# Transformer layer: two gated FFNs around mixed neighbourhood attention and retention

A Trainium2 kernel in Tile, and a series of changes to it. Each change is traced through the code, then its result is given.

The kernel runs a gated FFN, a mixing block of neighbourhood attention and decayed retention, and a second FFN over 1024 tokens of width 1024. Each fp32 operand of a matrix product is split into a high and a low `F32R` part, and `mm3` adds three products of the parts into a PSUM bank of tag `ps`, of which there are six. `FfnIn.run` forms the FFN input products with seven Winograd products over 512-token halves, from operands that `Winograd.put` builds as `norm_T` transposes each token block. `out_proj` streams activations back from DRAM for groups of up to three token blocks, two banks per block, and `Ep` normalises, adds the residual and stores each block. Semaphores are generated from the reads and writes of each tile, and a tag's slots bound how far later work runs ahead.

## The inputs

The reference program's inputs, by name, type and shape:

~~~text
x: float32 [1, 1024, 1024]
ffn1_pre_norm: float32 [1, 1024]
ffn1_w_in: float32 [1, 1024, 5632]
ffn1_w_out: float32 [1, 2816, 1024]
ffn1_post_norm: float32 [1, 1024]
mix_pre_norm: float32 [1, 1024]
w_mix_in: float32 [1, 1024, 6656]
ret_decay_fwd: float32 [1, 4]
ret_decay_bwd: float32 [1, 4]
na_rel_bias: float32 [1, 8, 15, 31]
w_ret_out: float32 [1, 1024, 1024]
w_na_out: float32 [1, 512, 1024]
w_mix_out: float32 [1, 1024, 1024]
mix_post_norm: float32 [1, 1024]
ffn2_pre_norm: float32 [1, 1024]
ffn2_w_in: float32 [1, 1024, 5632]
ffn2_w_out: float32 [1, 2816, 1024]
ffn2_post_norm: float32 [1, 1024]
~~~

## The kernel

This version passes the check below.

~~~python
from contextlib import ExitStack
import numpy as np
import concourse.bass as bass
import concourse.tile as tile
from concourse import mybir
from concourse.masks import make_identity
from concourse._compat import with_exitstack
F32 = mybir.dt.float32
F32R = mybir.dt.float32r
AF = mybir.ActivationFunctionType
ALU = mybir.AluOpType
AX = mybir.AxisListType
PSUM = bass.MemoryType.PSUM
DRAM = bass.MemoryType.DRAM
P = 128
D = 1024
S = 1024
KT = D // P
TT = S // P
DFF = 2816
FT = DFF // P
EPS = 1e-6
RH = 4
NHP = 4
KEY_OFF = (0, 8, 24, 32)
RET_SCALE = 128 ** -0.5
class Core:
    def __init__(self, tc, const, wpool, psum, dram):
        self.tc, self.nc = tc, tc.nc
        self.const, self.wpool, self.psum, self.dram = const, wpool, psum, dram
        nc = self.nc
        self.ident = const.tile([P, P], F32, name="ident")
        make_identity(nc, self.ident)
        self.mhalf = const.tile([P, 8], F32, name="mhalf")
        nc.gpsimd.memset(self.mhalf, -0.5)
        self.small = None
    def split(self, h, l, src, scale=None):
        nc = self.nc
        hf = h.bitcast(F32)
        if scale is None:
            nc.scalar.copy(h, src)
            nc.vector.tensor_tensor(l, src, hf, ALU.subtract)
        else:
            nc.scalar.activation(h, src, AF.Copy, scale=scale)
            nc.vector.scalar_tensor_tensor(l, src, scale, hf, op0=ALU.mult, op1=ALU.subtract)
    def store(self, dst, src):
        self.nc.gpsimd.dma_start(dst, src)
    def raw(self, src, n=D):
        raw = self.wpool.tile([P, D], F32, tag="wraw", name="wraw", bufs=3)
        self.nc.sync.dma_start(raw[:, :n], src)
        return raw
    def piece(self, src):
        h = self.wpool.tile([P, 512], F32R, tag="wh", name="wh", bufs=8)
        l = self.wpool.tile([P, 512], F32R, tag="wl", name="wl", bufs=8)
        self.split(h, l, src)
        return h, l
    def load_w(self, src):
        raw = self.raw(src)
        return [self.piece(raw[:, b * 512:(b + 1) * 512]) for b in range(2)]
    def mm3(self, ps, a, b, start, stop):
        mm = self.nc.tensor.matmul
        mm(ps, a[0], b[0], start=start, stop=False)
        mm(ps, a[0], b[1], start=False, stop=False)
        mm(ps, a[1], b[0], start=False, stop=stop)
    def bank(self, tag="ps", bufs=6):
        return self.psum.tile([P, 512], F32, tag=tag, name=tag, bufs=bufs)
    def rstd(self, ms, n):
        r = self.small.tile([P, 8], F32, tag="rstd", name="rstd", bufs=4)
        self.nc.gpsimd.tensor_tensor(r[:, :n], ms, self.mhalf[:, :n], ALU.pow)
        return r
    def norm_T(self, x, gain, t, pool, put):
        nc = self.nc
        xn = pool.tile([P, D], F32, tag="tmp", name="tmp", bufs=3)
        ss = self.small.tile([P, 2], F32, tag="ss", name="ss", bufs=4)
        nc.scalar.activation(xn, x, AF.Square, scale=1.0 / 32.0, accum_out=ss[:, 0:1])
        nc.vector.tensor_scalar(ss[:, 1:2], ss[:, 0:1], EPS, None, ALU.add)
        r = self.rstd(ss[:, 1:2], 1)
        nc.vector.scalar_tensor_tensor(xn, x, r[:, 0:1], gain, op0=ALU.mult, op1=ALU.mult)
        for g in range(2):
            pt = self.bank("pt", 2)
            for j in range(4):
                k = 4 * g + j
                nc.tensor.transpose(pt[:, j * P:(j + 1) * P], xn[:, k * P:(k + 1) * P], self.ident)
            put(t, g, pt.rearrange("p (k t) -> p k t", k=4))
    def proj_T(self, w, xop, nk, bank, h):
        for k in range(nk):
            ks = slice((k % 4) * P, (k % 4 + 1) * P)
            self.mm3(bank, [p[:, ks] for p in w[k // 4]], xop(k, h), k == 0, k == nk - 1)
    def out_proj(self, nk, lhs, wload, done, groups=((0, 1, 2), (3, 4, 5), (6, 7)), tail=2, keep=0):
        kept = {}
        for gi, toks in enumerate(groups):
            banks = {t: [self.bank() for _ in range(2)] for t in toks}
            order = list(range(nk))
            if kept:
                order = order[nk - keep:] + order[:nk - keep]
            def one(t, k, a, w):
                for b in range(2):
                    self.mm3(banks[t][b], a[t], w[b], k == order[0], k == order[-1])
            def weights(k):
                w = kept[k] if k in kept else wload(k)
                if gi == len(groups) - 2 and k >= nk - keep:
                    kept[k] = w
                return w
            tl = tail if len(toks) > 1 else 0
            for k in order[:nk - tl]:
                w, a = weights(k), lhs(k, toks)
                for t in toks:
                    one(t, k, a, w)
            last = [(k, lhs(k, toks), weights(k)) for k in order[nk - tl:]]
            for t in toks:
                for k, a, w in last:
                    one(t, k, a, w)
                done(t, banks[t])
class Filler:
    def __init__(self, gen):
        self.gen, self.marks = gen, set()
    def step(self):
        m = next(self.gen, "end")
        if m == "end":
            return False
        if m is not None:
            self.marks.add(m)
        return True
    def __call__(self, n):
        for _ in range(n):
            if not self.step():
                return
    def until(self, mark):
        while mark not in self.marks:
            assert self.step()
    def drain(self):
        while self.step():
            pass
class Ep:
    def __init__(self, c, pool, post, pre, half, resid, dst, put, last=(6, 7)):
        self.c, self.pool, self.half, self.resid, self.dst, self.put, self.last = c, pool, half, resid, dst, put, last
        nc = c.nc
        self.post = pool.tile([P, D], F32, tag="gpost", name="gpost", bufs=1)
        nc.sync.dma_start(self.post, post)
        self.pre = None
        if pre is not None:
            self.pre = pool.tile([P, D], F32, tag="gpre", name="gpre", bufs=1)
            nc.sync.dma_start(self.pre, pre)
    def __call__(self, t, banks):
        c, nc = self.c, self.c.nc
        y = self.pool.tile([P, D], F32, tag="tmp", name="tmp", bufs=3)
        x = self.pool.tile([P, D], F32, tag="epx", name="epx", bufs=2)
        nc.sync.dma_start(x, self.resid(t))
        ss = c.small.tile([P, 3], F32, tag="ss3", name="ss3", bufs=4)
        f = 4.0 if self.half else 1.0
        for b in range(2):
            nc.scalar.activation(y[:, b * 512:(b + 1) * 512], banks[b], AF.Square,
                                 scale=(1.0 / 16.0 if self.half else 1.0 / 32.0), accum_out=ss[:, b:b + 1])
        nc.vector.tensor_scalar(ss[:, 2:3], ss[:, 0:1], ss[:, 1:2], f * EPS, ALU.add, ALU.add)
        r = c.rstd(ss[:, 2:3], 1)
        for b in range(2):
            bs = slice(b * 512, (b + 1) * 512)
            nc.vector.scalar_tensor_tensor(y[:, bs], banks[b], r[:, 0:1], self.post[:, bs],
                                           op0=ALU.mult, op1=ALU.mult)
        (nc.vector if t in self.last else nc.gpsimd).tensor_tensor(x, y, x, ALU.add)
        c.store(self.dst(t), x)
        if self.pre is not None:
            c.norm_T(x, self.pre, t, self.pool, self.put)
def plain_put(c, xop):
    def put(t, g, pt):
        ts = slice(t * P, (t + 1) * P)
        c.split(xop[0][g][:, :, ts], xop[1][g][:, :, ts], pt)
    return put
class Winograd:
    NAMES = ("a11", "a12", "a22", "s1", "s2", "s3", "s4")
    def __init__(self, c, pool, tmp):
        self.c, self.tmp = c, tmp
        self.op = {n: [pool.tile([P, 4, 512], F32R, name=f"{n}{q}") for q in "hl"] for n in self.NAMES}
    def part(self, n, ts):
        return [q[:, :, ts] for q in self.op[n]]
    def put(self, t, g, pt):
        c, nc = self.c, self.c.nc
        ts = slice((t % 4) * P, (t % 4 + 1) * P)
        if t < 4:
            c.split(*self.part(("a11", "a12")[g], ts), pt)
            return
        def tmp():
            return self.tmp.tile([P, 4, P], F32, tag="cmb", name="cmb", bufs=4)
        h1, l1 = [q.bitcast(F32) for q in self.part("a11", ts)]
        h2, l2 = [q.bitcast(F32) for q in self.part("a12", ts)]
        if g == 0:
            self.a21, self.s3 = tmp(), tmp()
            nc.scalar.copy(self.a21, pt)
            eng = nc.gpsimd if t < 7 else nc.vector
            eng.tensor_tensor(self.s3, h1, self.a21, ALU.subtract)
            eng.tensor_tensor(self.s3, self.s3, l1, ALU.add)
            return
        a21, s3 = self.a21, self.s3
        c.split(*self.part("a22", ts), pt)
        nc.vector.tensor_tensor(a21, pt, a21, ALU.add)
        c.split(*self.part("s3", ts), s3)
        nc.vector.tensor_tensor(s3, pt, s3, ALU.subtract)
        c.split(*self.part("s1", ts), a21)
        c.split(*self.part("s2", ts), s3)
        eng = nc.gpsimd if t < 7 else nc.vector
        eng.tensor_tensor(s3, h2, s3, ALU.subtract)
        eng.tensor_tensor(s3, s3, l2, ALU.add)
        c.split(*self.part("s4", ts), s3)
def xslice(xop):
    def f(k, h):
        s = slice(h * 512, (h + 1) * 512)
        return xop[0][k // 4][:, k % 4, s], xop[1][k // 4][:, k % 4, s]
    return f
class FfnIn:
    def __init__(self, c, w_in, x, gd, held, saved):
        self.c, self.w_in, self.x, self.gd, self.held, self.saved = c, w_in, x, gd, held, saved
        self.begun = {}
    def product(self, a, b):
        bank = self.c.bank()
        ah, al = self.x.op[a]
        b = self.c.piece(b)
        for k in range(4):
            self.c.mm3(bank, [p[:, k * P:(k + 1) * P] for p in b], (ah[:, k], al[:, k]), k == 0, k == 3)
        return bank
    def lead(self, pool):
        n = self.held + self.saved
        for i in (*range(self.held, n), *range(self.held)):
            g = self.c.raw(self.w_in[i])
            ps = [self.product("a11", g[:, :512]), self.product("a12", g[:, 512:])]
            if i >= self.held:
                sb = [pool.tile([P, 512], F32, name=f"lead{i}{n}") for n in range(2)]
                for a, b in zip(sb, ps):
                    self.c.nc.scalar.copy(a, b)
                ps = sb
            self.begun[i] = ps
    def run(self, pool):
        c, nc = self.c, self.c.nc
        tt = nc.vector.tensor_tensor
        def tmp(tag, bufs):
            return pool.tile([P, 512], F32, tag=tag, name=tag, bufs=bufs)
        for i in range(FT):
            g, u = c.raw(self.w_in[i]), c.raw(self.w_in[FT + i])
            b11, b21, b12, b22 = g[:, :512], g[:, 512:], u[:, :512], u[:, 512:]
            t1, t2, t3, t4 = (tmp(f"t{n}", 1) for n in range(1, 5))
            c1, u2, u3 = tmp("c1", 2), tmp("u2", 2), tmp("u3", 2)
            gt = pool.tile([P, S], F32, tag="gt", name="gt", bufs=2)
            g0, g1 = gt[:, :512], gt[:, 512:]
            p1 = self.begun[i][0] if i < len(self.begun) else self.product("a11", b11)
            nc.scalar.copy(c1, p1)
            tt(t1, b12, b11, ALU.subtract)
            tt(t2, b22, t1, ALU.subtract)
            p6 = self.product("s2", t2)
            tt(u2, p6, c1, ALU.add)
            p2 = self.begun[i][1] if i < len(self.begun) else self.product("a12", b21)
            tt(c1, p2, c1, ALU.add)
            nc.scalar.activation(c1, c1, AF.Silu)
            tt(t3, b22, b12, ALU.subtract)
            p7 = self.product("s3", t3)
            tt(u3, p7, u2, ALU.add)
            p5 = self.product("s1", t1)
            tt(g1, p5, u3, ALU.add)
            tt(u2, p5, u2, ALU.add)
            tt(t4, b21, t2, ALU.subtract)
            p4 = self.product("a22", t4)
            tt(u3, p4, u3, ALU.add)
            nc.scalar.activation(u3, u3, AF.Silu)
            p3 = self.product("s4", b22)
            tt(g0, p3, u2, ALU.add)
            tt(g0, c1, g0, ALU.mult)
            tt(g1, u3, g1, ALU.mult)
            c.store(self.gd[i], gt)
ZIP = (0, 4, 1, 5, 2, 6, 3, 7)
def stream(c, pool, src, order=tuple(range(TT))):
    def lhs(k, toks):
        n = len(toks) * P
        p0 = order.index(toks[0]) * P
        raw = pool.tile([P, 384], F32, tag="graw", name="graw", bufs=2)
        h = pool.tile([P, 384], F32R, tag="gh", name="gh", bufs=3)
        l = pool.tile([P, 384], F32R, tag="gl", name="gl", bufs=3)
        c.nc.sync.dma_start(raw[:, :n], src(k)[:, p0:p0 + n])
        c.split(h[:, :n], l[:, :n], raw[:, :n])
        return {t: (h[:, j * P:(j + 1) * P], l[:, j * P:(j + 1) * P]) for j, t in enumerate(toks)}
    return lhs
def na_core(c, pool, hp, d, bias, fill):
    nc = c.nc
    raw = [pool.tile([P, S], F32, tag=f"{n}raw", name=f"{n}raw", bufs=1) for n in "qk"]
    op = []
    for j, n in enumerate("qk"):
        nc.sync.dma_start(raw[j], d[f"n{n}"][hp])
        h = pool.tile([P, S], F32R, tag=f"{n}h", name=f"{n}h", bufs=1)
        l = pool.tile([P, S], F32R, tag=f"{n}l", name=f"{n}l", bufs=1)
        c.split(h, l, raw[j])
        op.append((h, l))
    (qh, ql), (kh, kl) = op
    ot = pool.tile([P, 16, 64], F32, tag="ot", name="ot", bufs=1)
    vop = {}
    def vload(cb):
        vr = pool.tile([P, 4, P], F32, tag="vraw", name="vraw", bufs=2)
        vh = pool.tile([P, 4, P], F32R, tag="vh", name="vh", bufs=2)
        vl = pool.tile([P, 4, P], F32R, tag="vl", name="vl", bufs=2)
        nc.sync.dma_start(vr, d["nvg"][cb][:, :, hp * P:(hp + 1) * P].rearrange("t p d -> p t d"))
        c.split(vh, vl, vr)
        vop[cb] = vh, vl
    def scores(rg, cb, bt):
        s = pool.tile([P, 2, 384], F32, tag="s", name="s", bufs=2)
        p = pool.tile([P, 2, 384], F32, tag="p", name="p", bufs=2)
        st = c.small.tile([P, 6], F32, tag="nast", name="nast", bufs=4)
        r0, off = 4 * rg, KEY_OFF[cb]
        qs = slice((rg * 4 + cb) * P, (rg * 4 + cb + 1) * P)
        for e in range(2):
            es = slice(64 * e, 64 * e + 64)
            bk = c.bank()[:, :384]
            bv = bk.rearrange("p (r c) -> p r c", c=32)
            def kv(t):
                return t[es].rearrange("p (r c) -> p r c", c=64)[:, r0:r0 + 12, off:off + 32]
            c.mm3(bv, (qh[es, qs], ql[es, qs]), (kv(kh), kv(kl)), True, True)
            nc.vector.tensor_tensor_reduce(s[:, e], bk, bt[:, e], scale=1.0, scalar=-3.0e38,
                                           op0=ALU.add, op1=ALU.max, accum_out=st[:, e:e + 1])
        nc.vector.tensor_scalar(st[:, 2:4], st[:, 0:2], -1.0, None, ALU.mult)
        for e in range(2):
            nc.scalar.activation(p[:, e], s[:, e], AF.Exp, bias=st[:, 2 + e:3 + e], accum_out=st[:, 4 + e:5 + e])
        rc = c.small.tile([P, 2], F32, tag="narc", name="narc", bufs=4)
        nc.vector.reciprocal(rc, st[:, 4:6])
        for e in range(2):
            nc.vector.tensor_scalar(p[:, e], p[:, e], rc[:, e:e + 1], None, ALU.mult)
        return p
    def flip(p):
        pth = pool.tile([P, 6, P], F32R, tag="pth", name="pth", bufs=2)
        ptl = pool.tile([P, 6, P], F32R, tag="ptl", name="ptl", bufs=2)
        for g in range(2):
            pt = c.bank("pt", 2)
            for j in range(3):
                i = 3 * g + j
                nc.tensor.transpose(pt[:, j * P:(j + 1) * P], p[:, i % 2, (i // 2) * P:(i // 2 + 1) * P], c.ident)
            c.split(pth[:, 3 * g:3 * g + 3], ptl[:, 3 * g:3 * g + 3],
                    pt[:, :384].rearrange("p (k t) -> p k t", k=3))
        return pth, ptl
    def values(rg, cb, pt):
        pth, ptl = pt
        po = c.bank()
        vh, vl = vop[cb]
        for k in range(3):
            c.mm3(po[:, :256].rearrange("p (e t) -> p e t", e=2), (vh[:, rg + k], vl[:, rg + k]),
                  (pth[:, 2 * k:2 * k + 2], ptl[:, 2 * k:2 * k + 2]), k == 0, k == 2)
        for e in range(2):
            es = slice(64 * e, 64 * e + 64)
            nc.scalar.copy(ot[es, 8 * rg:8 * rg + 8, 16 * cb:16 * cb + 16],
                           po[es, e * P:(e + 1) * P].rearrange("p (r c) -> p r c", c=16))
    fill(14)
    prev = None
    for var, units in ((0, ((0, 0),)), (3, ((1, 0),)), (1, ((0, 1), (0, 2))), (4, ((1, 1), (1, 2))),
                       (2, ((0, 3),)), (5, ((1, 3),))):
        bt = pool.tile([P, 2, 384], F32, tag="bt", name="bt", bufs=2)
        nc.sync.dma_start(bt, bias[hp, var])
        for rg, cb in units:
            if cb not in vop:
                vload(cb)
            p = scores(rg, cb, bt)
            fill(3)
            if prev:
                pt = flip(prev[2])
                fill(3)
                values(prev[0], prev[1], pt)
                fill(2)
            prev = rg, cb, p
    fill(4)
    pt = flip(prev[2])
    fill(3)
    values(prev[0], prev[1], pt)
    c.store(d["no"][hp], ot.rearrange("p r c -> p (r c)"))
class Decays:
    def __init__(self, c, pool, logits, tabs):
        nc = c.nc
        t = pool.tile([P, 8, 6], F32, name="dect")
        x = pool.tile([P, 8], F32, name="decx")
        nc.sync.dma_start(x, logits)
        a, e, z, w, s, lg = (t[:, :, i] for i in range(6))
        nc.vector.tensor_scalar(a, x, -1.0, None, ALU.mult)
        nc.vector.tensor_tensor(a, a, x, ALU.min)
        nc.scalar.activation(e, a, AF.Exp)
        nc.vector.tensor_scalar(w, e, 2.0, None, ALU.add)
        nc.vector.reciprocal(w, w)
        nc.vector.tensor_tensor(z, e, w, ALU.mult)
        nc.vector.tensor_tensor(w, z, z, ALU.mult)
        nc.vector.memset(s, 1.0 / 17.0)
        for n in (15, 13, 11, 9, 7, 5, 3, 1):
            nc.vector.tensor_tensor(s, s, w, ALU.mult)
            nc.vector.tensor_scalar(s, s, 1.0 / n, None, ALU.add)
        nc.vector.tensor_tensor(s, s, z, ALU.mult)
        nc.vector.tensor_scalar(lg, x, 0.0, None, ALU.min)
        nc.vector.scalar_tensor_tensor(lg, s, -2.0, lg, op0=ALU.mult, op1=ALU.add)
        self.lg = lg
        tb = pool.tile([P, 4], F32, name="dectb")
        nc.sync.dma_start(tb, tabs[:, 256:260])
        df = pool.tile([P, 2, P], F32, name="decd")
        nc.sync.dma_start(df.rearrange("p a b -> p (a b)"), tabs[:, :256])
        self.qd = pool.tile([P, 2, RH], F32, name="decq")
        self.kd = pool.tile([P, 2, RH], F32, name="deck")
        self.gc = pool.tile([P, 2, RH], F32, name="decg")
        self.dm = pool.tile([P, RH, P], F32, name="decm")
        for b in range(2):
            ls = lg[:, 4 * b:4 * b + 4]
            nc.vector.tensor_scalar(self.qd[:, b], ls, tb[:, b:b + 1], None, ALU.mult)
            nc.vector.tensor_scalar(self.kd[:, b], ls, tb[:, 2 + b:3 + b], None, ALU.mult)
            nc.vector.tensor_scalar(self.gc[:, b], ls, 128.0, None, ALU.mult)
        for h in range(RH):
            nc.vector.tensor_scalar(self.dm[:, h], df[:, 0], lg[:, h:h + 1], None, ALU.mult)
            nc.vector.scalar_tensor_tensor(self.dm[:, h], df[:, 1], lg[:, 4 + h:5 + h], self.dm[:, h],
                                           op0=ALU.mult, op1=ALU.add)
        for q in (self.qd, self.kd, self.gc, self.dm):
            nc.scalar.activation(q, q, AF.Exp)
        for q in (self.kd, self.dm):
            nc.vector.tensor_scalar(q, q, RET_SCALE, None, ALU.mult)
def ret_core(c, pool, h, d, dec, fill):
    nc = c.nc
    NC = TT
    ops = {}
    raw = {}
    for n in "qk":
        raw[n] = pool.tile([P, S], F32, tag=f"{n}raw", name=f"{n}raw", bufs=1)
        nc.sync.dma_start(raw[n], d[f"r{n}"][h])
        hh = pool.tile([P, S], F32R, tag=f"{n}h", name=f"{n}h", bufs=1)
        ll = pool.tile([P, S], F32R, tag=f"{n}l", name=f"{n}l", bufs=1)
        c.split(hh, ll, raw[n])
        ops[n] = hh, ll
    def vchunk(cc):
        vr = pool.tile([P, 256], F32, tag="vraw", name="vraw", bufs=2)
        vh = pool.tile([P, 256], F32R, tag="vh", name="vh", bufs=2)
        vl = pool.tile([P, 256], F32R, tag="vl", name="vl", bufs=2)
        nc.sync.dma_start(vr, d["rv"][cc][:, h * 256:(h + 1) * 256])
        c.split(vh, vl, vr)
        return vh, vl
    def kdec(b):
        kh = pool.tile([P, NC, P], F32R, tag="kdh", name="kdh", bufs=1)
        kl = pool.tile([P, NC, P], F32R, tag="kdl", name="kdl", bufs=1)
        for g in range(2):
            pt = c.bank("pt", 2)
            for j in range(4):
                nc.tensor.transpose(pt[:, j * P:(j + 1) * P], raw["k"][:, (4 * g + j) * P:(4 * g + j + 1) * P], c.ident)
            c.split(kh[:, 4 * g:4 * g + 4], kl[:, 4 * g:4 * g + 4],
                    pt.rearrange("p (k t) -> p k t", k=4), scale=dec.kd[:, b, h:h + 1])
        return kh, kl
    def update(b, kd, cc, v, old):
        up = c.bank()[:, :256]
        c.mm3(up, (kd[0][:, cc], kd[1][:, cc]), v, True, True)
        new = pool.tile([P, 256], F32, tag=f"st{b}", name=f"st{b}", bufs=2)
        if old is None:
            nc.scalar.copy(new, up)
        else:
            nc.vector.scalar_tensor_tensor(new, old, dec.gc[:, b, h:h + 1], up, op0=ALU.mult, op1=ALU.add)
        return new
    sbh = pool.tile([P, NC - 1, 256], F32R, tag="sbh", name="sbh", bufs=1)
    sbl = pool.tile([P, NC - 1, 256], F32R, tag="sbl", name="sbl", bufs=1)
    fill(8)
    kb = kdec(1)
    fill(4)
    st = None
    for cc in range(NC - 1, 0, -1):
        st = update(1, kb, cc, vchunk(cc), st)
        c.split(sbh[:, cc - 1], sbl[:, cc - 1], st)
        fill(2)
    kf = kdec(0)
    fill(4)
    def scores(cc):
        cs = slice(cc * P, (cc + 1) * P)
        sc = c.bank()[:, :P]
        c.mm3(sc, (ops["k"][0][:, cs], ops["k"][1][:, cs]), (ops["q"][0][:, cs], ops["q"][1][:, cs]), True, True)
        a = pool.tile([P, P], F32, tag="a", name="a", bufs=2)
        ah = pool.tile([P, P], F32R, tag="ah", name="ah", bufs=2)
        al = pool.tile([P, P], F32R, tag="al", name="al", bufs=2)
        nc.vector.tensor_tensor(a, sc, dec.dm[:, h], ALU.mult)
        c.split(ah, al, a)
        return ah, al
    def values(cc, a, st, sf):
        cs = slice(cc * P, (cc + 1) * P)
        v = vchunk(cc)
        q = ops["q"][0][:, cs], ops["q"][1][:, cs]
        cross = c.bank()
        if cc > 0:
            c.mm3(cross[:, :256], q, sf, True, True)
        if cc < NC - 1:
            c.mm3(cross[:, 256:], q, (sbh[:, cc], sbl[:, cc]), True, True)
        inner = c.bank()[:, :256]
        c.mm3(inner, a, v, True, True)
        if cc < NC - 1:
            st = update(0, kf, cc, v, st)
            sf = (pool.tile([P, 256], F32R, tag="sfh", name="sfh", bufs=2),
                  pool.tile([P, 256], F32R, tag="sfl", name="sfl", bufs=2))
            c.split(sf[0], sf[1], st)
        y = pool.tile([P, 256], F32, tag="y", name="y", bufs=2)
        yn = pool.tile([P, 256], F32, tag="yn", name="yn", bufs=2)
        if cc == 0:
            nc.scalar.activation(y, cross[:, 256:], AF.Copy, scale=dec.qd[:, 1, h:h + 1])
        else:
            nc.scalar.activation(y, cross[:, :256], AF.Copy, scale=dec.qd[:, 0, h:h + 1])
            if cc < NC - 1:
                nc.vector.scalar_tensor_tensor(y, cross[:, 256:], dec.qd[:, 1, h:h + 1], y, op0=ALU.mult, op1=ALU.add)
        nc.vector.tensor_tensor(y, inner, y, ALU.add)
        ss = c.small.tile([P, 2], F32, tag="ss", name="ss", bufs=4)
        nc.scalar.activation(yn, y, AF.Square, scale=1.0 / 16.0, accum_out=ss[:, 0:1])
        nc.vector.tensor_scalar(ss[:, 1:2], ss[:, 0:1], EPS, None, ALU.add)
        r = c.rstd(ss[:, 1:2], 1)
        nc.vector.tensor_scalar(yn, y, r[:, 0:1], None, ALU.mult)
        return yn, st, sf
    def store(cc, yn):
        cs = slice(cc * P, (cc + 1) * P)
        rg = pool.tile([P, 2, P], F32, tag="rg", name="rg", bufs=2)
        nc.sync.dma_start(rg, d["rg"][2 * h:2 * h + 2, :, cs].rearrange("k p t -> p k t"))
        pt = c.bank("pt", 2)
        for j in range(2):
            nc.tensor.transpose(pt[:, j * P:(j + 1) * P], yn[:, j * P:(j + 1) * P], c.ident)
        yt = pool.tile([P, 2, P], F32, tag="yt", name="yt", bufs=2)
        nc.vector.tensor_tensor(yt, pt[:, :256].rearrange("p (k t) -> p k t", k=2), rg, ALU.mult)
        c.store(d["ry"][2 * h:2 * h + 2, :, cs].rearrange("k p t -> p k t"), yt)
    st, sf, yn = None, None, None
    a = scores(0)
    fill(3)
    for cc in range(NC):
        nxt = scores(cc + 1) if cc < NC - 1 else None
        fill(2)
        prev, (yn, st, sf) = yn, values(cc, a, st, sf)
        fill(3)
        if prev is not None:
            store(cc - 1, prev)
        fill(2)
        a = nxt
    fill(4)
    store(NC - 1, yn)
@with_exitstack
def trunk_layer(ctx: ExitStack, tc, x, g1a, w1i, w1o, g1b, gma, wmt, wnv, wrv, logits, dtab, rope, bias,
                wro, wno, wmo, gmb, g2a, w2i, w2o, g2b, out):
    nc = tc.nc
    const = ctx.enter_context(tc.tile_pool(name="const", bufs=1))
    wpool = ctx.enter_context(tc.tile_pool(name="w", bufs=1))
    psum = ctx.enter_context(tc.tile_pool(name="psum", bufs=1, space=PSUM))
    dram = ctx.enter_context(tc.tile_pool(name="dram", bufs=1, space=DRAM))
    c = Core(tc, const, wpool, psum, dram)
    c.small = const
    def dt(name, shape):
        return dram.tile(shape, F32, name=name)
    gd = [[dt(f"g{n}_{i}", [P, S]) for i in range(FT)] for n in range(2)]
    x1, x2 = dt("x1", [S, D]), dt("x2", [S, D])
    d = {
        "nq": dt("nq", [NHP, P, S]), "nk": dt("nk", [NHP, P, S]), "nv": dt("nv", [16, 64, 512]), "nvg": dt("nvg", [4, 4, P, 512]),
        "no": dt("no", [NHP, P, S]), "rq": dt("rq", [RH, P, S]), "rk": dt("rk", [RH, P, S]),
        "rv": dt("rv", [TT, P, D]), "rg": dt("rg", [8, P, S]), "ry": dt("ry", [8, P, S]),
        "sr": dt("sr", [8, P, S]), "sn": dt("sn", [8, P, S]), "z": dt("z", [8, P, S]), "m": dt("m", [8, P, S]),
    }
    def rows(a):
        return lambda t: a[t * P:(t + 1) * P, :]
    def xtiles(pool, tag):
        return [[pool.tile([P, 4, S], F32R, tag=tag, name=tag, bufs=4) for _ in range(2)] for _ in range(2)]
    right, left = ExitStack(), ExitStack()
    def pool(stack, name, side="left"):
        return stack.enter_context(tc.tile_pool(name=name, bufs=1, side=side))
    early = pool(left, "early")
    apool = pool(right, "a1", "right")
    with tc.tile_pool(name="norm1", bufs=1) as ep:
        wx = Winograd(c, apool, ep)
        g = ep.tile([P, D], F32, tag="gpre", name="gpre", bufs=1)
        nc.sync.dma_start(g, g1a)
        for t in range(TT):
            xt = ep.tile([P, D], F32, tag="epx", name="epx", bufs=2)
            nc.sync.dma_start(xt, x[t * P:(t + 1) * P, :])
            c.norm_T(xt, g, t, ep, wx.put)
        fin = FfnIn(c, w1i, wx, gd[0], 3, 2)
        fin.lead(early)
    gs = pool(left, "gs1")
    with tc.tile_pool(name="fin1", bufs=1) as fp:
        fin.run(fp)
    right.close()
    xpool = pool(right, "xm", "right")
    xm = xtiles(xpool, "xm")
    with tc.tile_pool(name="ep1", bufs=1) as ep:
        c.out_proj(FT, stream(c, gs, lambda k: gd[0][k]), lambda k: c.load_w(w1o[k]),
                   Ep(c, ep, g1b, gma, True, rows(x), rows(x1), plain_put(c, xm)))
    left.close()
    xs = xslice(xm)
    y_stack = ExitStack()
    with tc.tile_pool(name="mix", bufs=1, side="right") as mix:
        def ev():
            return mix.tile([P, S], F32, tag="ev", name="ev", bufs=3)
        def proj(i, evict, dst):
            w = c.load_w(wmt[i])
            e = ev()
            for h in range(2):
                b = c.bank()
                for k in range(KT):
                    ks = slice((k % 4) * P, (k % 4 + 1) * P)
                    c.mm3(b, [p[:, ks] for p in w[k // 4]], xs(k, h), k == 0, k == KT - 1)
                    yield
                evict(e, b, h)
            c.store(dst, e)
        def vproj(src, groups, done):
            for toks in groups:
                banks = {t: c.bank() for t in toks}
                for k in range(KT):
                    if k % 2 == 0:
                        w = c.load_w(src[k // 2])
                    for t in toks:
                        tt = slice(t * P, (t + 1) * P)
                        c.mm3(banks[t], (xm[0][k // 4][:, k % 4, tt], xm[1][k // 4][:, k % 4, tt]),
                              w[k % 2], k == 0, k == KT - 1)
                        yield
                for t in toks:
                    done(t, banks[t])
        def act(func):
            def f(e, b, h):
                nc.scalar.activation(e[:, h * 512:(h + 1) * 512], b, func)
            return f
        def evict_nq(e, b, h):
            o = e[:, h * 512:(h + 1) * 512].rearrange("p (cb r c) -> p cb r c", cb=4, c=16)
            i = b.rearrange("p (r cb c) -> p cb r c", cb=4, c=16)
            for cb in range(4):
                nc.scalar.activation(o[:, cb], i[:, cb], AF.Copy, scale=0.125)
        def done_nv(t, b):
            e = ev()
            nc.scalar.copy(e[:, :512], b)
            c.store(d["nv"][2 * t:2 * t + 2].rearrange("r c d -> (r c) d"), e[:, :512])
        def done_rv(j):
            def f(t, b):
                e = ev()
                nc.scalar.copy(e[:, :512], b)
                c.store(d["rv"][t][:, j * 512:(j + 1) * 512], e[:, :512])
            return f
        cs = mix.tile([P, 2, S], F32, name="rope")
        nc.sync.dma_start(cs, rope)
        def rotary(e, b, h):
            hs = slice(h * 512, (h + 1) * 512)
            t = mix.tile([P, 512], F32, tag="rot", name="rot", bufs=2)
            nc.vector.tensor_tensor(e[:, hs], b, cs[:, 0, hs], ALU.mult)
            nc.vector.tensor_tensor(t[0:64], b[64:128], cs[64:128, 1, hs], ALU.mult)
            nc.vector.tensor_tensor(t[64:128], b[0:64], cs[0:64, 1, hs], ALU.mult)
            nc.vector.tensor_tensor(e[:, hs], e[:, hs], t, ALU.add)
        def products():
            yield from vproj(wnv, ((0, 1, 2), (3, 4, 5), (6, 7)), done_nv)
            for cb in range(4):
                nc.sync.dma_start(d["nvg"][cb].rearrange("t (r c) d -> (t r) c d", r=4),
                                  d["nv"][:, KEY_OFF[cb]:KEY_OFF[cb] + 32, :])
            for hp in range(NHP):
                yield from proj(16 + hp, evict_nq, d["nq"][hp])
                yield from proj(20 + hp, act(AF.Copy), d["nk"][hp])
                yield f"na{hp}"
            for j in range(2):
                yield from vproj(wrv[j], ((0, 1, 2), (3, 4, 5), (6, 7)), done_rv(j))
            for h in range(RH):
                yield from proj(h, rotary, d["rq"][h])
                yield from proj(4 + h, rotary, d["rk"][h])
                for j in range(2):
                    yield from proj(8 + 2 * h + j, act(AF.Silu), d["rg"][2 * h + j])
                yield f"ret{h}"
            for i in range(8):
                yield from proj(24 + i, act(AF.Sigmoid), d["sr"][i])
                yield from proj(32 + i, act(AF.Sigmoid), d["sn"][i])
        dec = Decays(c, mix, logits, dtab)
        fill = Filler(products())
        with tc.tile_pool(name="na", bufs=1) as na:
            for hp in range(NHP):
                fill.until(f"na{hp}")
                na_core(c, na, hp, d, bias, fill)
        with tc.tile_pool(name="ret", bufs=1) as ret:
            fill(12)
            for h in range(RH):
                fill.until(f"ret{h}")
                ret_core(c, ret, h, d, dec, fill)
        ypool = pool(y_stack, "y")
        def load_op(src, h, l):
            for k in range(4):
                raw = c.raw(src[k])
                c.split(h[:, k], l[:, k], raw)
                fill(10)
        yop = xtiles(ypool, "xy")
        for g in range(2):
            load_op(d["ry"][4 * g:4 * g + 4], yop[0][g], yop[1][g])
        fill.drain()
    right.close()
    gs = pool(right, "gs2", "right")
    ys = xslice(yop)
    with tc.tile_pool(name="o", bufs=1, side="right") as opool, tc.tile_pool(name="ro", bufs=1) as ro:
        oop = tuple((opool.tile([P, 4, S], F32R, name=f"o{q}"),) for q in "hl")
        os_ = xslice(oop)
        for i in range(8):
            w = c.load_w(wro[i])
            if i == 2:
                load_op(d["no"], oop[0][0], oop[1][0])
            z = ro.tile([P, S], F32, tag="z", name="z", bufs=4)
            nc.sync.dma_start(z, d["sr"][i])
            for h in range(2):
                hs = slice(h * 512, (h + 1) * 512)
                b = c.bank()
                c.proj_T(w, ys, KT, b, h)
                nc.vector.tensor_tensor(z[:, hs], b, z[:, hs], ALU.mult)
            c.store(d["z"][i], z)
        for i in range(8):
            if i % 2 == 0:
                w = c.load_w(wno[i // 2])
            m = ro.tile([P, S], F32, tag="m", name="m", bufs=4)
            nc.sync.dma_start(m, d["sn"][i])
            z = ro.tile([P, S], F32, tag="z", name="z", bufs=4)
            nc.sync.dma_start(z, d["z"][i])
            for h in range(2):
                hs = slice(h * 512, (h + 1) * 512)
                b = c.bank()
                c.proj_T(w[i % 2:], os_, 4, b, h)
                nc.vector.tensor_tensor(m[:, hs], b, m[:, hs], ALU.mult)
                nc.vector.tensor_tensor(m[:, hs], m[:, hs], z[:, hs], ALU.add)
            for h in range(2):
                c.store(d["m"][i].rearrange("p (j h t) -> p j h t", h=2, t=P)[:, :, h],
                        m[:, h * 512:(h + 1) * 512].rearrange("p (j t) -> p j t", t=P))
    y_stack.close()
    a_stack = ExitStack()
    apool = pool(a_stack, "a2", "right")
    with tc.tile_pool(name="ep2", bufs=1) as ep:
        wx = Winograd(c, apool, ep)
        c.out_proj(KT, stream(c, gs, lambda k: d["m"][k], ZIP), lambda k: c.load_w(wmo[k]),
                   Ep(c, ep, gmb, g2a, False, rows(x1), rows(x2), wx.put, (3, 7)),
                   groups=(ZIP[0:3], ZIP[3:6], ZIP[6:8]))
        fin = FfnIn(c, w2i, wx, gd[1], 3, 0)
        fin.lead(None)
    with tc.tile_pool(name="fin2", bufs=1) as fp:
        fin.run(fp)
    a_stack.close()
    with tc.tile_pool(name="ep3", bufs=1) as ep:
        c.out_proj(FT, stream(c, gs, lambda k: gd[1][k]), lambda k: c.load_w(w2o[k]),
                   Ep(c, ep, g2b, None, True, rows(x2), rows(out), None))
    left.close()
    right.close()
def _consts():
    f = np.float32
    i = np.arange(P)
    dtab = np.zeros((P, 260), f)
    dtab[:, :P] = np.maximum(i[None, :] - i[:, None], 0)
    dtab[:, P:256] = np.maximum(i[:, None] - i[None, :], 0)
    dtab[:, 256], dtab[:, 257], dtab[:, 258], dtab[:, 259] = i + 1, P - i, P - 1 - i, i
    inv = (f(1.0) / (f(10000.0) ** np.linspace(0.0, 1.0, 64, dtype=f))).astype(f)
    ang = (np.arange(S, dtype=f)[:, None] * inv[None, :]).astype(f).T
    cos, sin = np.cos(ang).astype(f), np.sin(ang).astype(f)
    rope = np.stack([np.concatenate([cos, cos]), np.concatenate([sin, -sin])], axis=1)
    return dtab, np.ascontiguousarray(rope)
def _bias_tiles(rel):
    out = np.empty((4, 6, P, 2, 384), np.float32)
    q = np.arange(P)
    k = np.arange(384)
    for rg in range(2):
        for v, cb in enumerate((0, 1, 3)):
            qr, qc = (8 * rg + q // 16)[:, None], (16 * cb + q % 16)[:, None]
            kr, kc = (4 * rg + k // 32)[None], (KEY_OFF[cb] + k % 32)[None]
            rs, ws = np.clip(qr - 4, 0, 8), np.clip(qc - 8, 0, 48)
            ok = (kr >= rs) & (kr < rs + 8) & (kc >= ws) & (kc < ws + 16)
            ri, ci = np.clip(kr - qr + 7, 0, 14), np.clip(kc - qc + 15, 0, 30)
            t = np.where(ok[None], rel[:, ri, ci], np.float32(-1e30))
            out[:, rg * 3 + v] = t.reshape(4, 2, P, 384).transpose(0, 2, 1, 3)
    return out
def _tiles_T(w, k):
    return np.ascontiguousarray(w.reshape(k, P, -1, P).transpose(2, 1, 0, 3).reshape(-1, P, k * P))
def kernel(**inputs):
    import concourse.bacc as _bacc
    from concourse.bass_utils import run_bass_kernel_spmd as _run
    a = {n: np.asarray(v)[0] for n, v in inputs.items()}
    def gain(n):
        return np.ascontiguousarray(np.broadcast_to(a[n][None], (P, D)))
    wm = a["w_mix_in"]
    wt = np.concatenate([wm[:, 0:1024], wm[:, 2048:4096], wm[:, 4608:6656]], axis=1)
    dtab, rope = _consts()
    logits = np.concatenate([a["ret_decay_fwd"], a["ret_decay_bwd"]])
    wno = _tiles_T(a["w_na_out"], 4).reshape(4, 2, P, 512).transpose(0, 2, 1, 3).reshape(4, P, D)
    arrays = [
        a["x"], gain("ffn1_pre_norm"), _tiles_T(a["ffn1_w_in"], KT), a["ffn1_w_out"].reshape(FT, P, D),
        gain("ffn1_post_norm"), gain("mix_pre_norm"), _tiles_T(wt, KT),
        wm[:, 4096:4608].reshape(4, 2, P, 512).transpose(0, 2, 1, 3).reshape(4, P, D),
        wm[:, 1024:2048].reshape(4, 2, P, 2, 512).transpose(3, 0, 2, 1, 4).reshape(2, 4, P, D), np.broadcast_to(logits[None], (P, 8)), dtab, rope,
        _bias_tiles(a["na_rel_bias"]), _tiles_T(a["w_ret_out"], KT), wno, a["w_mix_out"].reshape(KT, P, D),
        gain("mix_post_norm"), gain("ffn2_pre_norm"), _tiles_T(a["ffn2_w_in"], KT),
        a["ffn2_w_out"].reshape(FT, P, D), gain("ffn2_post_norm"),
    ]
    nc = _bacc.Bacc("TRN2", target_bir_lowering=False, num_devices=1)
    feeds, args = {}, []
    for i, v in enumerate(arrays):
        v = np.ascontiguousarray(v)
        feeds[f"in_{i}_dram"] = v
        args.append(nc.dram_tensor(f"in_{i}_dram", v.shape, mybir.dt.from_np(v.dtype), kind="ExternalInput").ap())
    args.append(nc.dram_tensor("out_0_dram", (S, D), F32, kind="ExternalOutput").ap())
    with tile.TileContext(nc) as tc:
        trunk_layer(tc, *args)
    r = _run(nc, [feeds], core_ids=[0])
    return r.results[0]["out_0_dram"].reshape(1, S, D)
~~~

## The check

Each version is built for the chip and then run in the instruction-level simulator with its race detector on. The run must end, and the outputs must be finite and agree with the reference within bounds. A version can fail by a data race (a PSUM bank conflict among them), a semaphore race, a deadlock, NaN or inf, wrong values, a read of memory that it has not written, or a refusal by the build. The simulator fills memory that was never written with NaN and refuses most reads of bytes that still belong to an earlier tile. Tile gives a tile its slot at its first write; tiles of one tag take their slots in the order in which the code first writes them, while other ready work may be reordered; a deadlock over slots is found when the kernel is built.

## Change 1, to the kernel above

~~~diff
--- before.py
+++ after.py
@@ -132,8 +132,8 @@
         while self.step():
             pass
 class Ep:
-    def __init__(self, c, pool, post, pre, half, resid, dst, put, last=(6, 7)):
-        self.c, self.pool, self.half, self.resid, self.dst, self.put, self.last = c, pool, half, resid, dst, put, last
+    def __init__(self, c, pool, post, pre, half, resid, dst, put):
+        self.c, self.pool, self.half, self.resid, self.dst, self.put = c, pool, half, resid, dst, put
         nc = c.nc
         self.post = pool.tile([P, D], F32, tag="gpost", name="gpost", bufs=1)
         nc.sync.dma_start(self.post, post)
@@ -157,7 +157,7 @@
             bs = slice(b * 512, (b + 1) * 512)
             nc.vector.scalar_tensor_tensor(y[:, bs], banks[b], r[:, 0:1], self.post[:, bs],
                                            op0=ALU.mult, op1=ALU.mult)
-        (nc.vector if t in self.last else nc.gpsimd).tensor_tensor(x, y, x, ALU.add)
+        (nc.gpsimd if t < 6 else nc.vector).tensor_tensor(x, y, x, ALU.add)
         c.store(self.dst(t), x)
         if self.pre is not None:
             c.norm_T(x, self.pre, t, self.pool, self.put)
@@ -186,7 +186,7 @@
         if g == 0:
             self.a21, self.s3 = tmp(), tmp()
             nc.scalar.copy(self.a21, pt)
-            eng = nc.gpsimd if t < 7 else nc.vector
+            eng = nc.gpsimd if t < 6 else nc.vector
             eng.tensor_tensor(self.s3, h1, self.a21, ALU.subtract)
             eng.tensor_tensor(self.s3, self.s3, l1, ALU.add)
             return
@@ -708,7 +708,7 @@
     with tc.tile_pool(name="ep2", bufs=1) as ep:
         wx = Winograd(c, apool, ep)
         c.out_proj(KT, stream(c, gs, lambda k: d["m"][k], ZIP), lambda k: c.load_w(wmo[k]),
-                   Ep(c, ep, gmb, g2a, False, rows(x1), rows(x2), wx.put, (3, 7)),
+                   Ep(c, ep, gmb, g2a, False, rows(x1), rows(x2), wx.put),
                    groups=(ZIP[0:3], ZIP[3:6], ZIP[6:8]))
         fin = FfnIn(c, w2i, wx, gd[1], 3, 0)
         fin.lead(None)
~~~

The change picks the engine of the residual add in Ep and of the first `s3` steps in `Winograd.put` by `t < 6`, dropping the `last` argument. Two things are to be checked: whether the sum in `x` is complete before `c.store` and `norm_T` read it on either engine, and whether `self.s3` stays ordered between its `g == 0` and `g == 1` steps when their engines differ.

In `Ep.__call__` two `nc.vector.scalar_tensor_tensor` calls write the two 512-column halves of `y`, and `nc.sync.dma_start(x, self.resid(t))` fills `x`. The line `(nc.gpsimd if t < 6 else nc.vector).tensor_tensor(x, y, x, ALU.add)` reads both and overwrites `x`. `c.store(self.dst(t), x)` and both readers in `norm_T` follow in program order on the same tile, so each carries a read-after-write dependency on the add. `x` and `y` are SBUF tiles, and the Trainium skill's page "PSUM — Partial Sum Buffer" bars GpSimd from PSUM, where neither tile lies. The sum is complete on either engine.

In `put` only token 6 changes engine: `t < 6` gives vector at `g == 0`, and `t < 7` gives GpSimd at `g == 1`. On the one tile `s3` stand, in order, the two vector steps, the split into `"s3"`, `nc.vector.tensor_tensor(s3, pt, s3, ALU.subtract)`, the split into `"s2"`, then GpSimd's two steps on `h2`, `s3` and `l2`. Each touches what the one before wrote or read, so a tracked dependency links every pair, and only the vector subtract among the arithmetic steps takes `pt` from PSUM. The order holds.

Verdict: it passes the check.

Result: the version passed the check.

## Change 2, on top of change 1

~~~diff
--- before.py
+++ after.py
@@ -699,9 +699,7 @@
                 c.proj_T(w[i % 2:], os_, 4, b, h)
                 nc.vector.tensor_tensor(m[:, hs], b, m[:, hs], ALU.mult)
                 nc.vector.tensor_tensor(m[:, hs], m[:, hs], z[:, hs], ALU.add)
-            for h in range(2):
-                c.store(d["m"][i].rearrange("p (j h t) -> p j h t", h=2, t=P)[:, :, h],
-                        m[:, h * 512:(h + 1) * 512].rearrange("p (j t) -> p j t", t=P))
+            c.store(d["m"][i], m)
     y_stack.close()
     a_stack = ExitStack()
     apool = pool(a_stack, "a2", "right")
~~~

The change stores each `m` tile to `d["m"][i]` in one plain transfer instead of two transfers that interleave its token blocks. Two things are to be checked: whether the single store follows the last write to both halves of `m`, and whether the columns that `stream` reads at `p0` under `ZIP` hold the tokens that `out_proj` assigns to them.

For each `i`, the loop over `h` writes `m[:, hs]` twice on the vector engine, a multiply and then an add, for columns 0 to 511 and 512 to 1023. `c.store(d["m"][i], m)` stands after that loop and reads the whole tile, so it depends on both adds. The store carries complete data, and column block `t` of `d["m"][i]` holds token block `t`.

`stream` is still called with `ZIP = (0, 4, 1, 5, 2, 6, 3, 7)` and reads from `p0 = order.index(toks[0]) * P`. Group (0, 4, 1) starts at 0 and reads blocks 0, 1, 2. Group (5, 2, 6) starts at 3 * 128 = 384 and reads blocks 3, 4, 5. Group (3, 7) starts at 6 * 128 = 768 and reads blocks 6, 7.

The returned dictionary assigns piece `j` to the `j`-th name in `toks`. Token 4 therefore gets block 1, 1 gets 2, 5 gets 3, 2 gets 4, 6 gets 5 and 3 gets 6; only 0 and 7 get their own. `Ep` adds these foreign projections to `rows(x1)` of the named token, so six of the eight blocks of the output are wrong.

Verdict: it gives wrong values.

Result: the version gave wrong values.

~~~text
output 0 (1, 1024, 1024): relative error 9.387e-01 (under 2e-2 is asked for); farthest at (0, 358, 778): 4.803230285644531 for -7.961034774780273
~~~

## Change 3, on top of change 1

~~~diff
--- before.py
+++ after.py
@@ -86,27 +86,17 @@
         for k in range(nk):
             ks = slice((k % 4) * P, (k % 4 + 1) * P)
             self.mm3(bank, [p[:, ks] for p in w[k // 4]], xop(k, h), k == 0, k == nk - 1)
-    def out_proj(self, nk, lhs, wload, done, groups=((0, 1, 2), (3, 4, 5), (6, 7)), tail=2, keep=0):
-        kept = {}
-        for gi, toks in enumerate(groups):
+    def out_proj(self, nk, lhs, wload, done, tail=2):
+        for toks in ((0, 1, 2), (3, 4, 5), (6, 7)):
             banks = {t: [self.bank() for _ in range(2)] for t in toks}
-            order = list(range(nk))
-            if kept:
-                order = order[nk - keep:] + order[:nk - keep]
             def one(t, k, a, w):
                 for b in range(2):
-                    self.mm3(banks[t][b], a[t], w[b], k == order[0], k == order[-1])
-            def weights(k):
-                w = kept[k] if k in kept else wload(k)
-                if gi == len(groups) - 2 and k >= nk - keep:
-                    kept[k] = w
-                return w
-            tl = tail if len(toks) > 1 else 0
-            for k in order[:nk - tl]:
-                w, a = weights(k), lhs(k, toks)
+                    self.mm3(banks[t][b], a[t], w[b], k == 0, k == nk - 1)
+            for k in range(nk - tail):
+                w, a = wload(k), lhs(k, toks)
                 for t in toks:
                     one(t, k, a, w)
-            last = [(k, lhs(k, toks), weights(k)) for k in order[nk - tl:]]
+            last = [(k, lhs(k, toks), wload(k)) for k in range(nk - tail, nk)]
             for t in toks:
                 for k, a, w in last:
                     one(t, k, a, w)
@@ -207,9 +197,10 @@
         return xop[0][k // 4][:, k % 4, s], xop[1][k // 4][:, k % 4, s]
     return f
 class FfnIn:
-    def __init__(self, c, w_in, x, gd, held, saved):
-        self.c, self.w_in, self.x, self.gd, self.held, self.saved = c, w_in, x, gd, held, saved
-        self.begun = {}
+    LEAD = 3
+    def __init__(self, c, w_in, x, gd):
+        self.c, self.w_in, self.x, self.gd = c, w_in, x, gd
+        self.begun = []
     def product(self, a, b):
         bank = self.c.bank()
         ah, al = self.x.op[a]
@@ -217,17 +208,9 @@
         for k in range(4):
             self.c.mm3(bank, [p[:, k * P:(k + 1) * P] for p in b], (ah[:, k], al[:, k]), k == 0, k == 3)
         return bank
-    def lead(self, pool):
-        n = self.held + self.saved
-        for i in (*range(self.held, n), *range(self.held)):
-            g = self.c.raw(self.w_in[i])
-            ps = [self.product("a11", g[:, :512]), self.product("a12", g[:, 512:])]
-            if i >= self.held:
-                sb = [pool.tile([P, 512], F32, name=f"lead{i}{n}") for n in range(2)]
-                for a, b in zip(sb, ps):
-                    self.c.nc.scalar.copy(a, b)
-                ps = sb
-            self.begun[i] = ps
+    def lead(self):
+        gs = [self.c.raw(self.w_in[i]) for i in range(self.LEAD)]
+        self.begun = [(self.product("a11", g[:, :512]), self.product("a12", g[:, 512:])) for g in gs]
     def run(self, pool):
         c, nc = self.c, self.c.nc
         tt = nc.vector.tensor_tensor
@@ -240,7 +223,7 @@
             c1, u2, u3 = tmp("c1", 2), tmp("u2", 2), tmp("u3", 2)
             gt = pool.tile([P, S], F32, tag="gt", name="gt", bufs=2)
             g0, g1 = gt[:, :512], gt[:, 512:]
-            p1 = self.begun[i][0] if i < len(self.begun) else self.product("a11", b11)
+            p1 = self.begun[i][0] if i < self.LEAD else self.product("a11", b11)
             nc.scalar.copy(c1, p1)
             tt(t1, b12, b11, ALU.subtract)
             tt(t2, b22, t1, ALU.subtract)
@@ -272,7 +255,7 @@
         raw = pool.tile([P, 384], F32, tag="graw", name="graw", bufs=2)
         h = pool.tile([P, 384], F32R, tag="gh", name="gh", bufs=3)
         l = pool.tile([P, 384], F32R, tag="gl", name="gl", bufs=3)
-        c.nc.sync.dma_start(raw[:, :n], src(k)[:, p0:p0 + n])
+        c.nc.sync.dma_start(raw[:, :n], src(k)[:, toks[0] * P:toks[0] * P + n])
         c.split(h[:, :n], l[:, :n], raw[:, :n])
         return {t: (h[:, j * P:(j + 1) * P], l[:, j * P:(j + 1) * P]) for j, t in enumerate(toks)}
     return lhs
@@ -548,7 +531,7 @@
     right, left = ExitStack(), ExitStack()
     def pool(stack, name, side="left"):
         return stack.enter_context(tc.tile_pool(name=name, bufs=1, side=side))
-    early = pool(left, "early")
+    gs = pool(left, "gs1")
     apool = pool(right, "a1", "right")
     with tc.tile_pool(name="norm1", bufs=1) as ep:
         wx = Winograd(c, apool, ep)
@@ -558,9 +541,8 @@
             xt = ep.tile([P, D], F32, tag="epx", name="epx", bufs=2)
             nc.sync.dma_start(xt, x[t * P:(t + 1) * P, :])
             c.norm_T(xt, g, t, ep, wx.put)
-        fin = FfnIn(c, w1i, wx, gd[0], 3, 2)
-        fin.lead(early)
-    gs = pool(left, "gs1")
+        fin = FfnIn(c, w1i, wx, gd[0])
+        fin.lead()
     with tc.tile_pool(name="fin1", bufs=1) as fp:
         fin.run(fp)
     right.close()
@@ -699,19 +681,16 @@
                 c.proj_T(w[i % 2:], os_, 4, b, h)
                 nc.vector.tensor_tensor(m[:, hs], b, m[:, hs], ALU.mult)
                 nc.vector.tensor_tensor(m[:, hs], m[:, hs], z[:, hs], ALU.add)
-            for h in range(2):
-                c.store(d["m"][i].rearrange("p (j h t) -> p j h t", h=2, t=P)[:, :, h],
-                        m[:, h * 512:(h + 1) * 512].rearrange("p (j t) -> p j t", t=P))
+            c.store(d["m"][i], m)
     y_stack.close()
     a_stack = ExitStack()
     apool = pool(a_stack, "a2", "right")
     with tc.tile_pool(name="ep2", bufs=1) as ep:
         wx = Winograd(c, apool, ep)
-        c.out_proj(KT, stream(c, gs, lambda k: d["m"][k], ZIP), lambda k: c.load_w(wmo[k]),
-                   Ep(c, ep, gmb, g2a, False, rows(x1), rows(x2), wx.put),
-                   groups=(ZIP[0:3], ZIP[3:6], ZIP[6:8]))
-        fin = FfnIn(c, w2i, wx, gd[1], 3, 0)
-        fin.lead(None)
+        c.out_proj(KT, stream(c, gs, lambda k: d["m"][k]), lambda k: c.load_w(wmo[k]),
+                   Ep(c, ep, gmb, g2a, False, rows(x1), rows(x2), wx.put))
+        fin = FfnIn(c, w2i, wx, gd[1])
+        fin.lead()
     with tc.tile_pool(name="fin2", bufs=1) as fp:
         fin.run(fp)
     a_stack.close()
~~~

The change runs every `out_proj` over tokens in natural order, stores `m` in natural order, and has `lead` hold three pairs of products in PSUM with none saved to SBUF. Two things are to be checked: whether `run` frees the held `ps` banks before its own products need them, and whether `Winograd.put` finds `a11` and `a12` of token `t - 4` written when it handles token `t`.

`lead` issues six products, two for each `i` of 0, 1, 2, and tag `ps` has `bufs=6`, so `run` starts with every bank held. At `i = 0` the line `nc.scalar.copy(c1, p1)` is the only reader of `begun[0][0]` and needs no new bank, so it frees one. `p6` takes that bank and `tt(u2, p6, c1)` frees it again; `tt(c1, p2, c1)` frees `begun[0][1]`. `p7`, `p5`, `p4` and `p3` then pass through two banks while four stay held. Iterations 1 and 2 free their own pairs in the same manner, their own products pass through banks already freed, and from `i = 3` all six banks circulate.

`put` writes `a11` and `a12` for `t < 4` at columns `(t % 4) * P`, and for a later `t` reads the same columns. The `norm1` loop visits 0 to 7 in order. In `ep2` the groups (0, 1, 2), (3, 4, 5), (6, 7) call `done` in that order, so tokens 4, 5, 6, 7 follow 0, 1, 2, 3. The splits precede the reads in program order on the same tiles, so the reads wait for them. `m` in natural order matches the columns at `toks[0] * P`.

Verdict: it passes the check.

Result: the version passed the check.

## Change 4, on top of change 1

~~~diff
--- before.py
+++ after.py
@@ -264,15 +264,13 @@
             tt(g0, c1, g0, ALU.mult)
             tt(g1, u3, g1, ALU.mult)
             c.store(self.gd[i], gt)
-ZIP = (0, 4, 1, 5, 2, 6, 3, 7)
-def stream(c, pool, src, order=tuple(range(TT))):
+def stream(c, pool, src):
     def lhs(k, toks):
         n = len(toks) * P
-        p0 = order.index(toks[0]) * P
         raw = pool.tile([P, 384], F32, tag="graw", name="graw", bufs=2)
         h = pool.tile([P, 384], F32R, tag="gh", name="gh", bufs=3)
         l = pool.tile([P, 384], F32R, tag="gl", name="gl", bufs=3)
-        c.nc.sync.dma_start(raw[:, :n], src(k)[:, p0:p0 + n])
+        c.nc.sync.dma_start(raw[:, :n], src(k)[:, toks[0] * P:toks[0] * P + n])
         c.split(h[:, :n], l[:, :n], raw[:, :n])
         return {t: (h[:, j * P:(j + 1) * P], l[:, j * P:(j + 1) * P]) for j, t in enumerate(toks)}
     return lhs
@@ -699,17 +697,15 @@
                 c.proj_T(w[i % 2:], os_, 4, b, h)
                 nc.vector.tensor_tensor(m[:, hs], b, m[:, hs], ALU.mult)
                 nc.vector.tensor_tensor(m[:, hs], m[:, hs], z[:, hs], ALU.add)
-            for h in range(2):
-                c.store(d["m"][i].rearrange("p (j h t) -> p j h t", h=2, t=P)[:, :, h],
-                        m[:, h * 512:(h + 1) * 512].rearrange("p (j t) -> p j t", t=P))
+            c.store(d["m"][i], m)
     y_stack.close()
     a_stack = ExitStack()
     apool = pool(a_stack, "a2", "right")
     with tc.tile_pool(name="ep2", bufs=1) as ep:
         wx = Winograd(c, apool, ep)
-        c.out_proj(KT, stream(c, gs, lambda k: d["m"][k], ZIP), lambda k: c.load_w(wmo[k]),
+        c.out_proj(KT, stream(c, gs, lambda k: d["m"][k]), lambda k: c.load_w(wmo[k]),
                    Ep(c, ep, gmb, g2a, False, rows(x1), rows(x2), wx.put),
-                   groups=(ZIP[0:3], ZIP[3:6], ZIP[6:8]))
+                   groups=((0, 4, 1), (5, 2, 6), (3, 7)), tail=3)
         fin = FfnIn(c, w2i, wx, gd[1], 3, 0)
         fin.lead(None)
     with tc.tile_pool(name="fin2", bufs=1) as fp:
~~~

The change stores `m` in natural token order, removes `ZIP` and the `order` argument of `stream`, and writes the second `out_proj`'s token groups as literals with `tail=3`. Two things are to be checked: whether the `gh`, `gl`, `wh` and `wl` slots cover three tail steps held at once, and whether the columns read from `toks[0] * P` belong to the tokens named in each group.

With `tail=3`, the list `last` keeps three results of `lhs` and three of `weights`. That is three `gh` and three `gl` tiles against `bufs=3`, and six `wh` and six `wl` pieces against `bufs=8`. The main loop's matmuls release their operands without needing the tail, and the tail's matmuls write banks their group already owns, so the slots suffice.

`c.store(d["m"][i], m)` puts token block `t` at column `t * P`. `lhs` reads `n` contiguous columns from `toks[0] * P` and hands piece `j` to the `j`-th token of the group. Group (0, 4, 1) reads columns 0 to 383, which are blocks 0, 1, 2. Group (5, 2, 6) reads 640 to 1023, which are blocks 5, 6, 7. Group (3, 7) reads 384 to 639, which are blocks 3, 4.

Token 4 is thus computed from block 1, token 1 from block 2, token 2 from block 6, token 6 from block 7 and token 7 from block 4. Only 0, 5 and 3 lead a group and get their own data. `Ep` adds the other five to the wrong rows of `x1`, and the output is wrong there.

Verdict: it gives wrong values.

Result: the version gave wrong values.

~~~text
output 0 (1, 1024, 1024): relative error 8.549e-01 (under 2e-2 is asked for); farthest at (0, 917, 1007): -5.597471714019775 for 6.817655086517334
~~~

## Change 5, on top of change 1

~~~diff
--- before.py
+++ after.py
@@ -186,7 +186,7 @@
         if g == 0:
             self.a21, self.s3 = tmp(), tmp()
             nc.scalar.copy(self.a21, pt)
-            eng = nc.gpsimd if t < 6 else nc.vector
+            eng = nc.gpsimd if t < 7 else nc.vector
             eng.tensor_tensor(self.s3, h1, self.a21, ALU.subtract)
             eng.tensor_tensor(self.s3, self.s3, l1, ALU.add)
             return
~~~

The change moves the `g == 0` computation of `self.s3` in `Winograd.put` to GpSimd for token 6, leaving only token 7 on the vector engine. Two things are to be checked: whether the operands `h1`, `self.a21` and `l1` are in SBUF and written before those steps, and whether the `cmb` slots are released in an order that lets later tokens proceed.

For `t >= 4`, `h1` and `l1` are views of the two `a11` tiles of `self.op`, which live in `apool` in SBUF. `self.a21` is a `cmb` tile, filled from the PSUM tile `pt` by `nc.scalar.copy(self.a21, pt)` just before the steps. Token 6 reads the columns that token 2's split wrote; token 2 precedes it in the `norm1` loop and in `ZIP` order. Program order on the same tiles makes the GpSimd steps wait for those writes. The Trainium skill's page "PSUM — Partial Sum Buffer" keeps GpSimd away from PSUM, and none of the three operands is there, so the steps are legal.

Tag `cmb` has `bufs=4` and each of tokens 4 to 7 writes two tiles, `a21` then `s3`. Tokens 4 and 5 fill the four slots. Token 4's `a21` ends at the split into `"s1"` and its `s3` at the split into `"s4"`; both need only token 4's two `pt` tiles and the `a11` and `a12` columns that token 0 wrote. Token 6's first writes take those slots, and token 7's take token 5's. No release waits on a later token's tile, so GpSimd's added work for token 6 closes no circle.

Verdict: it passes the check.

Result: the version passed the check.

## Change 6, on top of change 1

~~~diff
--- before.py
+++ after.py
@@ -218,11 +218,10 @@
             self.c.mm3(bank, [p[:, k * P:(k + 1) * P] for p in b], (ah[:, k], al[:, k]), k == 0, k == 3)
         return bank
     def lead(self, pool):
-        n = self.held + self.saved
-        for i in (*range(self.held, n), *range(self.held)):
+        for i in range(self.saved + self.held):
             g = self.c.raw(self.w_in[i])
             ps = [self.product("a11", g[:, :512]), self.product("a12", g[:, 512:])]
-            if i >= self.held:
+            if i < self.saved:
                 sb = [pool.tile([P, 512], F32, name=f"lead{i}{n}") for n in range(2)]
                 for a, b in zip(sb, ps):
                     self.c.nc.scalar.copy(a, b)
~~~

The change makes `lead` visit tiles in ascending order, copying the first `saved` pairs of products to SBUF and leaving the last `held` pairs in PSUM. Two things are to be checked: whether `self.begun` maps each index to that tile's own products, and whether `run` can obtain a `ps` bank for each product it issues while the held pairs await their readers.

In the first FFN `held` is 3 and `saved` is 2. The loop visits `i` of 0 to 4 and stores `self.begun[i] = ps`, with the products of `self.w_in[i]`. Pairs 0 and 1 are copied to SBUF tiles and their banks released; pairs 2, 3 and 4 stay in PSUM. Every index maps to its own products.

Three held pairs are six banks, and tag `ps` has `bufs=6`. At `i = 0`, `run` copies `p1` from SBUF into `c1`, then issues `p6 = self.product("s2", t2)`, whose first matmul needs a bank. A bank frees only when pair 2, 3 or 4 is read, and pair 2's first product is read by `nc.scalar.copy(c1, p1)` at `i = 2`.

That copy needs a third `c1`, and the tag has two slots, taken by iterations 0 and 1. The `c1` of iteration 0 is released after `tt(g0, c1, g0, ALU.mult)`, which needs `g0` from `p3` and `u2`, and `u2` needs `p6`. So `p6` waits for a bank, the bank for the third `c1`, that `c1` for iteration 0, and iteration 0 for `p6`. The circle is closed.

Verdict: it deadlocks.

Result: the version deadlocked.

~~~text
DeadlockException: Deadlock detected!
Tile c1_833 (needed by I-837, InstTensorCopy from kernel.py::243) is waiting for a slot of tag 'c1' (without tag= or offset=, a tile's tag is its name) of pool 'fin1' (bufs=2); all of that tag's slots are held by c1_605, c1_719.
Tile ps_612 (needed by I-617, InstMatmult from kernel.py::62) is waiting for a slot of tag 'ps' (without tag= or offset=, a tile's tag is its name) of pool 'psum' (bufs=6); all of that tag's slots are held by ps_484, ps_501, ps_520, ps_537, ps_556, ps_573.
Tile wh_786 (needed by I-788, InstTensorCopy from kernel.py::41) is waiting for a slot of tag 'wh' (without tag= or offset=, a tile's tag is its name) of pool 'w' (bufs=8); all of that tag's slots are held by wh_613, wh_634, wh_652, wh_672, wh_691, wh_727, wh_748, wh_766.
[cut]
~~~

## Change 7, on top of change 3

~~~diff
--- before.py
+++ after.py
@@ -176,7 +176,7 @@
         if g == 0:
             self.a21, self.s3 = tmp(), tmp()
             nc.scalar.copy(self.a21, pt)
-            eng = nc.gpsimd if t < 6 else nc.vector
+            eng = nc.gpsimd if t < 7 else nc.vector
             eng.tensor_tensor(self.s3, h1, self.a21, ALU.subtract)
             eng.tensor_tensor(self.s3, self.s3, l1, ALU.add)
             return
@@ -229,7 +229,7 @@
             tt(t2, b22, t1, ALU.subtract)
             p6 = self.product("s2", t2)
             tt(u2, p6, c1, ALU.add)
-            p2 = self.begun[i][1] if i < len(self.begun) else self.product("a12", b21)
+            p2 = self.begun[i][1] if i < self.LEAD else self.product("a12", b21)
             tt(c1, p2, c1, ALU.add)
             nc.scalar.activation(c1, c1, AF.Silu)
             tt(t3, b22, b12, ALU.subtract)
@@ -247,11 +247,9 @@
             tt(g0, c1, g0, ALU.mult)
             tt(g1, u3, g1, ALU.mult)
             c.store(self.gd[i], gt)
-ZIP = (0, 4, 1, 5, 2, 6, 3, 7)
-def stream(c, pool, src, order=tuple(range(TT))):
+def stream(c, pool, src):
     def lhs(k, toks):
         n = len(toks) * P
-        p0 = order.index(toks[0]) * P
         raw = pool.tile([P, 384], F32, tag="graw", name="graw", bufs=2)
         h = pool.tile([P, 384], F32R, tag="gh", name="gh", bufs=3)
         l = pool.tile([P, 384], F32R, tag="gl", name="gl", bufs=3)
~~~

The change puts token 6's `g == 0` steps in `Winograd.put` on GpSimd, tests `p2` against `self.LEAD`, and removes `ZIP` and the `order` argument of `stream`. Two things are to be checked: whether `self.s3` is finished on GpSimd before the `g == 1` call splits it, and whether `self.begun` has an entry for every `i` below `LEAD`.

For token 6 at `g == 0`, GpSimd now runs `eng.tensor_tensor(self.s3, h1, self.a21, ALU.subtract)` and `eng.tensor_tensor(self.s3, self.s3, l1, ALU.add)` on SBUF tiles. Both cover the same partitions, so each core re-reads only what it wrote. At `g == 1`, `c.split(*self.part("s3", ts), s3)` reads the tile with a scalar copy and a vector subtract, and each depends on the second GpSimd step. The Trainium skill's "GPSIMD Engine Reference" states that an instruction completes only when all eight cores have drained their writes, so that wait covers all 128 partitions. The later vector overwrite of `s3` follows the split's reads by the same tracking.

`self.begun` is built from `gs`, one pair for each `i` in `range(self.LEAD)`, which gives entries 0, 1, 2. `fin.lead()` precedes `fin.run(fp)` in both blocks, so `self.begun[i][1]` exists whenever `i < self.LEAD`, and `p1` uses the same bound.

In `stream` the DMA line reads from `toks[0] * P`, and the groups (0, 1, 2), (3, 4, 5), (6, 7) are consecutive in sources stored in token order, so dropping `order` changes no address.

Verdict: it passes the check.

Result: the version passed the check.
